# A change to a kernel

A Trainium2 kernel in raw Bass. Each change is traced through the code before it is run; then its result is given, and at the end why.

## The inputs

From the reference program:

~~~python
D_MODEL = 1024
BATCH = 1
SEQ = 512
DEPTH = 2
SC_WIDTH = D_MODEL // 2
SC_KERNEL = 3
MLA_HEADS = 8
MLA_NOPE = 64
MLA_ROPE = 32
MLA_V = 64
MLA_Q_RANK = 384
MLA_KV_RANK = 256
ROPE_BASE = 10000.0
Q_BLOCK = 128
IN_COLS = 3 * SC_WIDTH + MLA_Q_RANK + MLA_KV_RANK + MLA_ROPE
MIX_WIDTH = SC_WIDTH + MLA_HEADS * MLA_V
CONF_KERNEL = 31
CONF_WIDTH = D_MODEL
D_FF = 4 * D_MODEL
N_EVEN = (DEPTH + 1) // 2
N_ODD = DEPTH // 2
EPS = 1e-6
DEPTH_2 = 1
CHUNK = 64
N_META = 16
D_MIX = D_MODEL
D_ATTN = D_MIX // 2
HEAD_DIM = 64
N_HEADS = D_ATTN // HEAD_DIM
D_POOL = D_MIX - D_ATTN
POOL_WINDOWS = (2, 4, 8, 16)
N_POOL_GROUPS = len(POOL_WINDOWS)
POOL_GROUP_DIM = D_POOL // N_POOL_GROUPS
D_IN = 3 * D_ATTN + N_HEADS + D_POOL
D_FF_2 = ((8 * D_MODEL + 3 * 256 - 1) // (3 * 256)) * 256
_drawn_inputs = setup_inputs
def setup_inputs(seed=0):
    out = dict(first_inputs(seed))
    for name, value in second_inputs(seed + 1).items():
        if name != "x":
            out[name + "_2"] = value
    return out
def setup_inputs(seed=0):
    import zlib
    import numpy as np
    out = dict(_drawn_inputs(seed))
    spreads = {}
    factors = {'even_q_norm': 8.0,
     'even_kv_norm': 8.0,
     'odd_b_pw1': 4.906,
     'odd_b_dw': 2.672,
     'odd_ln_b': 5.287,
     'odd_b_pw2': 3.254,
     'meta_tokens_2': 3.384,
     'norm1_w_2': 3.858,
     'q_norm_w_2': 8.0,
     'k_norm_w_2': 8.0,
     'norm2_w_2': 3.206}
    for name, (base, spread) in spreads.items():
        noise = np.random.default_rng([zlib.crc32(name.encode()), seed]).standard_normal(out[name].shape)
        drawn = base * np.exp(spread * noise) if base else spread * noise
        out[name] = __import__('jax').numpy.asarray(drawn.astype(out[name].dtype))
    for name, factor in factors.items():
        out[name] = (out[name] * factor).astype(out[name].dtype)
    return out
~~~

## The kernel

This version passes the check below. Parts that the changes do not touch are left out, as marked.

~~~python
from contextlib import ExitStack
import numpy as np
import concourse.bass as bass
from concourse import mybir
F32 = mybir.dt.float32
F32R = mybir.dt.float32r
I32 = mybir.dt.int32
ALU = mybir.AluOpType
ACT = mybir.ActivationFunctionType
AX = mybir.AxisListType
P = 128
D = 1024
S = 512
KT = D // P
EPS = 1e-6
NEG = -1e30
RING = 4
SLOTS = 8
SCW = 512
# ... lines 20 to 26 stand in the diff
DVE_TAPS = 18
POOL_TAPS = TAPS - PE_TAPS - DVE_TAPS
FF = 4096
CHUNK = 16
NCHUNK = FF // P // CHUNK
META = 16
# ... lines 33 to 35 left out
DECAY_DMAS = HEADS * 2 * 2
# ... lines 37 to 52 left out
BLOCK0, TILE0 = {}, {}
NBLK = NTILE = 0
for _name, _b, _t in _PHASES:
    BLOCK0[_name], TILE0[_name] = NBLK, NTILE
    NBLK += _b
    NTILE += _t
_JOBS = [("x0", KT, D), ("q_lat", 3, QR), ("kv_lat", 2, KVR), ("meta", 1, D), ("m1", KT, D), ("x1", KT, D),
         ("m2", KT, D), ("x2", KT, D), ("ln", KT, D), ("m3", KT, D), ("x3", KT, D), ("m4", KT, D),
         ("x4", KT, D), ("x5", KT, D)]
JOB = {name: i for i, (name, _, _) in enumerate(_JOBS)}
SSQ_ADDS = [sum(t - (name[0] == "x") for name, t, _ in _JOBS[:i + 1]) for i in range(len(_JOBS))]
JOB_D = [d for _, _, d in _JOBS]
OPERANDS = ["x0", "x1", "x2", "ln", "x3", "x4", "x5"]
# ... lines 66 to 75 stand in the diff
for _i, _x in enumerate(PW1):
    PW1_TILE[_x] = _i
    PW1_BLOCK[_x] = _b
    _b += 1
# ... lines 80 to 86 stand in the diff
    with ctx:
        def sb(name, shape, dt=F32):
            return ctx.enter_context(nc.sbuf_tensor(name, shape, dt))
        def sem(name):
            return ctx.enter_context(nc.semaphore(name))
        KB = 1024
# ... lines 93 to 98 left out
        XH = sb("XH", [P, KT, S], F32R)
        XL = sb("XL", [P, KT, S], F32R)
        tmp = sb("tmp", [P, 2, S])
        sqb = sb("sqb", [P, 2, S])
# ... lines 103 to 122 left out
        A = nc.lookup_mloc(arena).addr
        MA = nc.lookup_mloc(m_area).addr
        QH = at("QH", A, 0, [P, HEADS, S], F32R)
        QL = at("QL", A, 16 * KB, [P, HEADS, S], F32R)
        KH = at("KH", A, 32 * KB, [P, HEADS, S], F32R)
        KL = at("KL", A, 48 * KB, [P, HEADS, S], F32R)
# ... lines 129 to 134 left out
        LH = at("LH", A, 64 * KB, [P, 5, S], F32R)
        LL = at("LL", A, 74 * KB, [P, 5, S], F32R)
        trig = at("trig", A, 84 * KB, [P, 2, S])
# ... lines 138 to 143 stand in the diff
        pos_i = at("pos_i", MA, 0, [P, S], I32)
        ang = at("ang", MA, 2 * KB, [P, S])
# ... lines 146 to 149 left out
        U = at("U", A, 0, [P, 2, UW])
# ... lines 151 to 163 left out
        P2H = at("P2H", A, 54 * KB, [P, 2, 5, 2 * P], F32R)
        P2L = at("P2L", A, 64 * KB, [P, 2, 5, 2 * P], F32R)
# ... lines 166 to 178 left out
        PS = ctx.enter_context(nc.psum_tensor("PS", [P, 8, S], F32))
        STAT, RB, HB, META_BANK = 4, 5, 6, 7
# ... lines 181 to 197 left out
        blocks_done = sem("blocks_done")
# ... lines 199 to 211 left out
        angles = sem("angles")
        trig_done = sem("trig_done")
# ... lines 214 to 222 stand in the diff
        inv_sum, p_done = sem("inv_sum"), sem("p_done")
        t_done, ph_done, pl_done, pv_done = sem("t_done"), sem("ph_done"), sem("pl_done"), sem("pv_done")
# ... lines 225 to 235 left out
        heads_done = sem("heads_done")
# ... lines 237 to 242 left out
        UNITS = HEADS * 4
# ... lines 244 to 258 left out
        def _(sp):
# ... lines 260 to 283 left out
            sp.wait_ge(rope_done, 1)
            for src, dst in ((rope_h, KH), (rope_l, KL)):
                by_parity = dst[:].bitcast(F32).rearrange("p (h two) s -> p two h s", two=2)
                for half in range(2):
                    for odd in range(2):
                        row = (0 if odd else NOPE) + half * HALF
                        sp.dma_start(by_parity[row:row + HALF, odd],
                                     src[0:HALF, half].bitcast(F32).unsqueeze(1).broadcast_to((HALF, HEADS // 2, S))
# ... lines 292 to 303 stand in the diff
                for r, cum in ((0, cum_h), (1, cum_l)):
                    for a in range(4):
# ... lines 306 to 315 left out
        def _(pool):
# ... lines 317 to 325 left out
            for half in range(2):
                rows = slice(half * HD, (half + 1) * HD)
                pool.wait_ge(consts, 6 + half)
                pool.memset(headones[rows, rows], 1.0).then_inc(consts, 1)
            def lo_range(a, b):
                def lo(n):
                    pool.wait_ge(w_hi, n + 1)
                    pool.tensor_tensor(wl[:, n % RING], raw[:, n % RING], wh[:, n % RING].bitcast(F32),
                                       ALU.subtract).then_inc(w_lo, 1)
                while a % RING:
                    lo(a)
                    a += 1
                if b // RING > a // RING:
                    with pool.Fori(a // RING, b // RING, 1) as g:
                        for j in range(RING):
                            pool.wait_ge(w_hi, g * RING + (j + 1))
                            pool.tensor_tensor(wl[:, j], raw[:, j], wh[:, j].bitcast(F32), ALU.subtract).then_inc(w_lo, 1)
                for n in range(max(a, b // RING * RING), b):
                    lo(n)
            def zero_rows(parts, blocks, before):
                pool.wait_ge(w_lo, blocks)
                for i, t in enumerate(parts):
                    pool.memset(t[:].bitcast(F32).rearrange("p (h two) s -> p two h s", two=2)[32:64, 1],
                                0.0).then_inc(rows_zero, 1)
                    pool.wait_ge(rows_zero, before + i + 1)
# ... lines 351 to 359 left out
            def add_squares(entry):
                before = SSQ_ADDS[JOB[entry]] - (KT - 1)
                for k in range(1, KT):
# ... lines 363 to 365 left out
                    pool.tensor_tensor(ssq[:], ssq[:], sqb[:, k % 2], ALU.add).then_inc(ssq_adds, 1)
            for n in range(3):
                pool.wait_ge(w_hi, n + 1)
                pool.tensor_tensor(wl[:, n], raw[:, n], wh[:, n].bitcast(F32), ALU.subtract).then_inc(w_lo, 1)
# ... lines 370 to 379 stand in the diff
            add_squares("x1")
            lo_range(BLOCK0["mlp0_up0"] + 4, n0 + 4)
            add_squares("x2")
            done = n0 + 4
            def lo_to(n):
                nonlocal done
                for i in range(done, n):
                    pool.wait_ge(w_hi, i + 1)
                    pool.tensor_tensor(wl[:, i % RING], raw[:, i % RING], wh[:, i % RING].bitcast(F32),
                                       ALU.subtract).then_inc(w_lo, 1)
                done = max(done, n)
# ... lines 391 to 397 left out
            def add_sum(j):
# ... lines 399 to 401 left out
                    pool.tensor_tensor(sum1[:], sum1[:], conv[:, j], ALU.add).then_inc(sum1_done, 1)
                else:
# ... lines 404 to 423 stand in the diff
            add_squares("x3")
            lo_range(BLOCK0["mlp1_up0"] + 4, BLOCK0["w_in_2"] + 4)
            add_squares("x4")
            lo_range(BLOCK0["w_in_2"] + 4, BLOCK0["w_out_2"] + 4)
            normalise(1)
            lo_range(BLOCK0["w_out_2"] + 4, BLOCK0["ffn_up"] + 4)
            add_squares("x5")
            lo_range(BLOCK0["ffn_up"] + 4, NBLK)
        NCONST = 8
        @block.scalar
        def _(sc):
            chain = [0]
            def step(ins):
                chain[0] += 1
                ins.then_inc(act, 1)
                sc.wait_ge(act, chain[0])
            def hi(n):
# ... lines 441 to 444 left out
                if n >= RING:
                    sc.wait_ge(blocks_done, n - RING + 1)
                sc.activation(wh[:, j], raw[:, j], ACT.Copy).then_inc(w_hi, 1)
            def hi_range(a, b):
# ... lines 449 to 452 left out
                if rounds > 1:
                    g0 = a // RING
                    with sc.Fori(g0, g0 + rounds, 1) as g:
                        for j in range(RING):
                            sc.wait_ge(raw_in[j], g * 16 + 16)
                            sc.wait_ge(blocks_done, g * RING + (j - RING + 1))
                            sc.activation(wh[:, j], raw[:, j], ACT.Copy).then_inc(w_hi, 1)
# ... lines 460 to 470 left out
            def keep_r2(entry):
                sc.wait_ge(rb_done, JOB[entry] + 1)
                sc.activation(r2[:], PS[:, RB], ACT.Copy).then_inc(r2_done, 1)
            def operand(entry):
                o = OPN[entry]
                for k in range(KT):
# ... lines 477 to 482 left out
                    sc.activation(XH[:, k], X[:, k], ACT.Copy, scale=ENTRY_GAIN[entry](k)).then_inc(xh, 1)
# ... lines 484 to 491 left out
                    sc.activation(sqb[:, k % 2], X[:, k], ACT.Square).then_inc(squares, 1)
# ... lines 493 to 501 left out
            sc.activation(ident_r[:], ident[:], ACT.Copy).then_inc(consts_r, 1)
            sc.activation(mask_r[:], hexp[:, 0], ACT.Copy).then_inc(consts_r, 1)
# ... lines 504 to 521 left out
            hi_range(15, BLOCK0["up_q"] + 4)
            ev = [0]
            def ev_copy(dst, src, **kw):
                ev[0] += 1
                sc.activation(dst, src, ACT.Copy, **kw).then_inc(ev_hi, 1)
            def heads_hi(dst, phase, t, done):
                b = (TILE0[phase] + t + (2 if phase == "up_q" else 0)) % 4
                sc.wait_ge(blocks_done, done)
                ev_copy(dst[0:NOPE, 2 * t], PS[0:NOPE, b])
                ev_copy(dst[NOPE:P, 2 * t + 1], PS[NOPE:P, b])
# ... lines 532 to 537 stand in the diff
            heads_hi(QH, "up_q", 2, nq + 3)
            heads_hi(QH, "up_q", 3, nq + 3)
            hi(nq + 6)
            for t in range(4):
                heads_hi(KH, "up_kn", t, BLOCK0["up_kn"] + 1)
            hi(nq + 7)
            for t in range(4):
# ... lines 545 to 552 stand in the diff
                for s in range(UNITS + 6):
                    if s < UNITS:
# ... lines 555 to 560 stand in the diff
                    u = s - 3
                    if 0 <= u < UNITS:
                        pair, q = u // 2, slice(P * (u % 2), P * (u % 2) + P)
                        if pair >= 2:
                            sc.wait_ge(pv_done, U0 // 2 + pair - 1)
# ... lines 566 to 573 stand in the diff
                            sc.activation(P2H[0:META, pair % 2, 4, q], small, ACT.Copy).then_inc(act, 1)
                            sc.activation(P2H[:, pair % 2, 0:i + 1, q], main, ACT.Copy).then_inc(ph_done, 1)
                            chain[0] += 1
# ... lines 577 to 586 stand in the diff
            nw = BLOCK0["w_out"]
            hi_range(nq + 9, nw + 8 + 4)
# ... lines 589 to 601 left out
            for i, (kind, j) in enumerate(PW1):
                if kind == "g":
                    sc.wait_ge(gate_z, j + 1)
                    sc.activation(sqb[:, 0], tmp[:, 1], ACT.Sigmoid, bias=col("b_pw1", KT + j)).then_inc(gate_s, 1)
                    sc.wait_ge(u_done, j + 1)
                    if j >= 2:
                        sc.wait_ge(blocks_done, n0 + PW1_BLOCK[("c", j - 2)] + 1)
                    sc.activation(UH[:, j % 2], U[:, j % 2], ACT.Copy).then_inc(uh_done, 1)
                    for t in range(POOL_TAPS):
                        if t == 0:
                            if j >= 2:
                                sc.wait_ge(conv_done, j - 1)
                            dst = acc_p[:, j % 2]
                        else:
                            if j:
                                sc.wait_ge(pool_taps, (j - 1) * (POOL_TAPS - 1) + t)
                            dst = tapped[:, t - 1]
# ... lines 619 to 625 stand in the diff
            for k in range(KT):
                sc.wait_ge(centred, k + 1)
                if k >= 2:
                    sc.wait_ge(ssq_adds, SSQ_ADDS[JOB["x2"]] + k - 1)
                sc.activation(sqb[:, k % 2], conv[:, k], ACT.Square).then_inc(squares, 1)
            root("ln")
            for k in range(KT):
# ... lines 633 to 635 left out
                sc.activation(sqb[:, k % 2], tmp[:, k % 2], ACT.Silu, bias=col("ln_b", k)).then_inc(ln_s, 1)
                sc.wait_ge(ln_s, k + 1)
                sc.activation(XH[:, k], sqb[:, k % 2], ACT.Copy).then_inc(xh, 1)
# ... lines 639 to 660 left out
            def pool_operand(t):
                sc.wait_ge(pooled_done, t + 1)
                sc.activation(pool_h[:, t], pooled[:, t], ACT.Copy).then_inc(pool_hi, 1)
# ... lines 664 to 674 left out
            sc.wait_ge(act, chain[0])
# ... lines 676 to 698 left out
            for t in range(4):
                sc.wait_ge(blocks_done, n0 + 18)
# ... lines 701 to 706 left out
            sc.wait_ge(blocks_done, BLOCK0["ffn_up"])
# ... lines 708 to 714 left out
            def silu(pair):
                sc.wait_ge(gate_z, pair + (KT + 1))
                sc.activation(sqb[:, 0], tmp[:, 0], ACT.Silu).then_inc(gate_s, 1)
# ... lines 718 to 720 left out
            with sc.Fori(1, HT2 // 2, 1) as g:
                for j in range(RING):
# ... lines 723 to 725 left out
                    sc.wait_ge(blocks_done, n - RING + 1)
                    sc.activation(wh[:, slot], raw[:, slot], ACT.Copy).then_inc(w_hi, 1)
# ... lines 728 to 731 left out
        def _(v):
            chain = [0]
            def step(ins):
                chain[0] += 1
                ins.then_inc(dve, 1)
                v.wait_ge(dve, chain[0])
            def sig(ins, s, n):
                ins.then_inc(s, 1)
                v.wait_ge(s, n)
            def tt(out, a, b, op):
                return v.tensor_tensor(out, a, b, op)
# ... lines 743 to 748 left out
            def f(ap):
                return ap.bitcast(F32)
# ... lines 751 to 763 left out
            def operand(entry):
                o, r = OPN[entry], R2N[entry]
                def update(k):
# ... lines 767 to 769 left out
                    tt(X[:, k], X[:, k], tmp[:, k % 2], ALU.add).then_inc(x_new, 1)
                def split(k):
                    v.wait_ge(xh, KT * o + k + 1)
                    stt(XL[:, k], X[:, k], ENTRY_GAIN[entry](k), f(XH[:, k]), ALU.mult, ALU.subtract).then_inc(xl, 1)
# ... lines 774 to 785 left out
            def scaled(dst, T, done, rows=P):
                v.wait_ge(blocks_done, done)
# ... lines 788 to 803 left out
            def square_latent(i):
                step(tt(sqb[:, 0], lat[:, i], lat[:, i], ALU.mult))
                add_squares(sqb[:, 0])
            def norm_latent(i, g):
# ... lines 808 to 825 stand in the diff
            latent(3, False)
            v.wait_ge(pos_in, 16)
# ... lines 828 to 833 left out
            scaled(tmp[:, 0], T0 + 5, n0 + 6)
# ... lines 835 to 840 left out
            scaled(tmp[:, 1], T0 + 6, n0 + 7)
            scaled(gate_c[:, 0], T0 + 7, n0 + 8)
            factor("kv_lat")
            scaled(gate_c[:, 1], T0 + 8, n0 + 9)
            v.wait_ge(rb_done, JOB["kv_lat"] + 1)
# ... lines 846 to 853 stand in the diff
            ssq_n[0] += 1
            sig(v.tensor_reduce(ssq[:, 0:META], meta_n[:].rearrange("p k t -> p t k"), AX.X, ALU.add),
# ... lines 856 to 860 left out
            for i in range(4):
                scaled(sqb[:, 0], T0 + 11 + i, n0 + 12 + i)
                step(tt(gated[:, i, 1:S + 1], sqb[:, 0], gate_c[:, i], ALU.mult))
# ... lines 864 to 874 left out
            for i in range(4):
                scaled(sqb[:, 0], T0 + 15 + i, n0 + 16 + i)
                sig(tt(y_conv[:, i], y_conv[:, i], sqb[:, 0], ALU.mult), y_ready, i + 1)
            lo_n = [0]
            def ev_sub(dst, src, hi_part):
                lo_n[0] += 1
                v.wait_ge(ev_hi, lo_n[0])
                return tt(dst, src, f(hi_part), ALU.subtract)
            def heads_lo(H, L, phase, t):
                b = (TILE0[phase] + t + (2 if phase == "up_q" else 0)) % 4
                ev_sub(L[0:NOPE, 2 * t], PS[0:NOPE, b], H[0:NOPE, 2 * t]).then_inc(ev_lo, 1)
# ... lines 886 to 902 stand in the diff
                    if s < UNITS:
                        v.wait_ge(s_done, U0 + s + 1)
# ... lines 905 to 907 left out
                    if 0 <= u < UNITS:
# ... lines 909 to 911 left out
                    if 0 <= u < UNITS:
                        pair, q = u // 2, slice(P * (u % 2), P * (u % 2) + P)
                        v.wait_ge(ph_done, U0 + u + 1)
                        main, small = turned_area(layer, u)
                        if layer == 0:
# ... lines 917 to 931 stand in the diff
                        tt(XL[rows, y], PS[rows, result_bank(layer, h)], f(XH[rows, y]), ALU.subtract).then_inc(yl_done, 1)
            attention(0)
            def outputs(phase, job, bias=None):
                v.wait_ge(stat_done, JOB[job])
                for m in range(KT):
                    T = TILE0[phase] + m
                    v.wait_ge(blocks_done, BLOCK0[phase] + m + 1)
                    if bias:
                        sig(ts(M[:, m], PS[:, T % 4], bias(m), ALU.add), bank_free, T + 1)
# ... lines 941 to 950 left out
            def mlp(layer, entry, out_job):
                operand(entry)
                v.wait_ge(r2_done, R2N[entry] + 1)
                for c in range(NCHUNK):
# ... lines 955 to 958 left out
                    with v.Fori(0, CHUNK // 4, 1) as g:
                        for j in range(4):
                            T = g * 4 + (T0 + j)
                            own = g * 8 + (base + 2 * j)
                            v.wait_ge(blocks_done, g * 4 + (n0 + j + 1))
                            tt(tmp[:, 0], PS[:, (T0 + j) % 4], r2[:], ALU.mult).then_inc(bank_free, 1)
                            v.wait_ge(bank_free, T + 1)
                            stt(tmp[:, 1], tmp[:, 0], 0.0, tmp[:, 0], ALU.max, ALU.mult).then_inc(dve, 1)
                            v.wait_ge(dve, own + 1)
                            v.tensor_copy(HH[:, g * 4 + j], tmp[:, 1]).then_inc(dve, 1)
                            v.wait_ge(dve, own + 2)
                            tt(HL[:, g * 4 + j], tmp[:, 1], f(HH[:, g * 4 + j]), ALU.subtract).then_inc(hid, 1)
# ... lines 971 to 978 left out
                    with v.Fori(0, KT // 4, 1) as g:
                        for j in range(4):
                            m = g * 4 + j
                            v.wait_ge(blocks_done, g * 8 + (n0 + 2 * j + 2))
# ... lines 983 to 988 left out
                            if last:
                                tt(tmp[:, 0], M[:, m], M[:, m], ALU.mult).then_inc(dve, 1)
                                v.wait_ge(dve, g * 4 + (base + j + 1))
                                tt(ssq[:], ssq[:], tmp[:, 0], ALU.add).then_inc(ssq_adds, 1)
# ... lines 993 to 999 left out
            v.wait_ge(r2_done, R2N["x2"] + 1)
# ... lines 1001 to 1003 left out
            for kind, j in PW1:
# ... lines 1005 to 1008 left out
                elif kind == "g":
                    v.wait_ge(blocks_done, done)
                    tt(tmp[:, 1], PS[:, T % 4], r2[:], ALU.mult).then_inc(gate_z, 1)
# ... lines 1012 to 1016 left out
                    for t in range(PE_TAPS, PE_TAPS + DVE_TAPS):
                        a = acc[:, b, t % 2]
                        w, src = col("w_dw", j * TAPS + t), U[:, b, t:t + S]
                        if t < PE_TAPS + 2:
                            ins = ts(a, src, w, ALU.mult)
                        else:
                            v.wait_ge(dve, chain[0] - (1 if t > PE_TAPS + 2 else 0))
# ... lines 1024 to 1031 left out
                else:
                    v.wait_ge(blocks_done, done)
# ... lines 1034 to 1039 left out
            for k in range(KT + 1):
                if k < KT:
                    stt(conv[:, k], PS[:, HB], -1.0 / D, conv[:, k], ALU.mult, ALU.add).then_inc(centred, 1)
# ... lines 1043 to 1047 left out
            for k in range(KT + 1):
                if k < KT:
                    if k >= 2:
                        v.wait_ge(ln_s, k - 1)
                    stt(tmp[:, k % 2], conv[:, k], col("ln_g", k), PS[:, RB], ALU.mult, ALU.mult).then_inc(ln_z, 1)
                if k:
                    v.wait_ge(xh, KT * OPN["ln"] + k)
                    tt(XL[:, k - 1], sqb[:, (k - 1) % 2], f(XH[:, k - 1]), ALU.subtract).then_inc(xl, 1)
# ... lines 1056 to 1112 left out
            def pool_tile(i):
# ... lines 1114 to 1117 left out
                src, w = u2, 1
                for d in range(i + 1):
                    dst = pool_a[:, d % 2]
# ... lines 1121 to 1167 left out
            with v.Fori(0, HT2 // 2, 1) as g:
                for j in range(2):
# ... lines 1170 to 1182 left out
                    tt(HL[:, p], tmp[:, 1], f(HH[:, p]), ALU.subtract).then_inc(hid, 1)
# ... lines 1184 to 1186 left out
            for m in range(KT):
                v.wait_ge(blocks_done, n0 + 3 * m + 3)
                tt(X[:, m], X[:, m], PS[:, (T0 + m) % 4], ALU.add).then_inc(bank_free, 1)
        @block.tensor
        def _(pe):
# ... lines 1192 to 1197 left out
            def keep_busy(count, out):
                for _ in range(count):
                    pe.matmul(out, ident_r[:], ident_r[:].unsqueeze(1).broadcast_to((P, out.shape[-1] // P, P)),
                              start=True, stop=True)
# ... lines 1202 to 1228 left out
            def tile(n, T, hooks={}, meta_out=None):
# ... lines 1230 to 1240 left out
                ins.then_inc(blocks_done, 1)
            def enter(phase, operand, hook_job=None):
# ... lines 1243 to 1246 left out
                for k in range(KT):
                    pe.wait_ge(xh, x0 + k + 1)
                    pe.wait_ge(xl, x0 + k + 1)
                    for t in range(3):
                        ins = products(PS[:, (T0 + t) % 4], *weight(n0 + t, k), XH[:, k], XL[:, k], k == 0, k == KT - 1)
                        if k == KT - 1:
                            ins.then_inc(blocks_done, 1)
# ... lines 1254 to 1282 left out
            for b in range(3):
                open_block(n0 + b)
                up(n0 + b, 0, T0 + 2 * b, 0, 3)
                up(n0 + b, 3, T0 + 2 * b + 1, 0, 3).then_inc(blocks_done, 1)
# ... lines 1287 to 1290 left out
            ins.then_inc(blocks_done, 1)
# ... lines 1292 to 1299 left out
            ins.then_inc(blocks_done, 1)
            def attention(layer):
                U0, H0 = layer * UNITS, layer * HEADS
                def scores(u):
                    h, i = divmod(u, 4)
                    q = slice(i * P, (i + 1) * P)
                    out = score_area(layer, u)
                    ring = 3 if layer == 0 else 2
# ... lines 1308 to 1313 stand in the diff
                        return
                    rows = slice(64 * (h % 2), 64 * (h % 2) + 64)
                    pair, a, b = h // 2, 32 * (h % 4), h // 4
                    w = P * (i + 1) + META
                    qh, ql, kh, kl = (x[rows, pair] for x in (Q2H, Q2L, K2H, K2L))
# ... lines 1319 to 1324 left out
                def turn(u):
# ... lines 1326 to 1329 left out
                    main, small = turned_area(layer, u)
# ... lines 1331 to 1339 left out
                def values(pair):
                    h, half = divmod(pair, 2)
                    ring = 2 if layer == 0 else 1
                    if half == 0 and h >= ring:
                        pe.wait_ge(yl_done, H0 + h - ring + 1)
                    cols_v = slice(h // 2 * P, h // 2 * P + P)
                    o = PS[:, result_bank(layer, h), half * 2 * P:(half + 1) * 2 * P]
                    keep_busy(W_VALUES[layer], o)
                    pe.wait_ge(pl_done, U0 + 2 * pair + 2)
                    if layer == 0:
                        for k in range(4):
                            ins = products(o, VH[:, k, cols_v], VL[:, k, cols_v], PH[:, pair % 2, k],
                                           PL[:, pair % 2, k], k == 0, k == 3)
                    else:
                        ph, pl = P2H[:, pair % 2], P2L[:, pair % 2]
                        products(o, V2H[0:META, 4, cols_v], V2L[0:META, 4, cols_v], ph[0:META, 4], pl[0:META, 4],
                                 True, False)
                        last = 2 * half + 1
                        for k in range(last + 1):
                            q = slice(P if k == last else 0, 2 * P)
# ... lines 1360 to 1379 stand in the diff
            norm_out("m1")
            def mlp(layer, entry, out_job):
                for c in range(NCHUNK):
# ... lines 1383 to 1385 left out
                    with pe.Fori(1 if c == 0 else 0, CHUNK // 4, 1) as g:
                        for j in range(4):
# ... lines 1388 to 1392 left out
                            ins.then_inc(blocks_done, 1)
                    h0 = (layer * NCHUNK + c) * CHUNK
                    n0, T0 = BLOCK0[f"mlp{layer}_down{c}"], TILE0[f"mlp{layer}_down{c}"]
                    with pe.Fori(0, KT // 4, 1) as g:
                        for j in range(4):
                            pe.wait_ge(bank_free, g * 4 + (T0 + j - 3))
                            for b in range(2):
# ... lines 1400 to 1405 left out
                                ins.then_inc(blocks_done, 1)
# ... lines 1407 to 1410 left out
            for kind, j in PW1[4:]:
# ... lines 1412 to 1418 left out
                for t in range(PE_TAPS):
# ... lines 1420 to 1423 left out
                    if t % SLOTS == SLOTS - 1 or t == PE_TAPS - 1:
                        ins.then_inc(blocks_done, 1)
            keep_busy(W_MEAN, PS[:, META_BANK])
            pe.wait_ge(sum1_done, KT)
            pe.matmul(PS[:, HB], ones[:], sum1[:], start=True, stop=True).then_inc(mean_done, 1)
# ... lines 1429 to 1436 left out
            def head_stat(e):
# ... lines 1438 to 1441 left out
                else:
                    pe.wait_ge(hsd, e)
                    pe.wait_ge(heads_done, e)
# ... lines 1445 to 1472 left out
            ins.then_inc(blocks_done, 1)
# ... lines 1474 to 1477 left out
            for i in range(4):
# ... lines 1479 to 1482 left out
                for kk in range(2):
# ... lines 1484 to 1487 left out
                    for t in range(4):
                        q = slice(t * P, (t + 1) * P)
# ... lines 1490 to 1500 stand in the diff
            pe.wait_ge(yl_done, 2 * HEADS)
            for m in range(KT):
# ... lines 1503 to 1505 left out
            with pe.Fori(1, HT2 // 2, 1) as g:
                for j in range(4):
# ... lines 1508 to 1511 left out
                    ins.then_inc(blocks_done, 1)
            h0 = 2 * NCHUNK * CHUNK
            n0, T0 = BLOCK0["ffn_down"], TILE0["ffn_down"]
            with pe.Fori(0, KT // 4, 1) as g:
                for j in range(4):
                    pe.wait_ge(bank_free, g * 4 + (T0 + j - 3))
                    for b in range(3):
# ... lines 1519 to 1524 left out
                        ins.then_inc(blocks_done, 1)
# ... lines 1526 to 1538 left out
    for half in range(2):
# ... lines 1540 to 1558 left out
    for layer in range(2):
# ... lines 1560 to 1570 left out
    for kind, j in PW1:
# ... lines 1572 to 1582 left out
    n0 = BLOCK0["w_in_2"]
# ... lines 1584 to 1590 left out
    n0 = BLOCK0["w_in_2b"]
# ... lines 1592 to 1652 left out
~~~

## The check

Each version is built for the chip and then run in the instruction-level simulator with its race detector on. The run must end, and the outputs must be finite and agree with the reference within bounds. A version can fail by a data race, a semaphore race, a deadlock, NaN or inf, wrong values, a read of memory that it has not written, or a refusal by the build. The simulator fills memory that was never written with NaN and refuses most reads of bytes that still belong to an earlier tile.

## Change 1, to the kernel above

~~~diff
--- before.py
+++ after.py
@@ -20,7 +20,7 @@
 QR, KVR, ROPE, HEADS, NOPE, DV = 384, 256, 32, 8, 64, 64
 QK = NOPE + ROPE
 HALF = ROPE // 2
-K_ROPE_DMAS, Q_ROPE_DMAS = 2 * 2 * 2, 2 * 2 * HEADS
+K_ROPE_DMAS, Q_ROPE_DMAS = 2 * 2 * 2, 2 * 2
 TAPS = 31
 PAD = TAPS // 2
 PE_TAPS = 8
@@ -66,10 +66,10 @@
 OPN = {name: i for i, name in enumerate(OPERANDS)}
 ENTRIES = ["x0", "x1", "x2", "x3", "x4", "x5"]
 R2N = {name: i for i, name in enumerate(ENTRIES)}
-PW1 = [("a", 0), ("g", 0), ("a", 1), ("g", 1), ("c", 0)]
+PW1 = [("a", 0), ("g", 0), ("a", 1), ("g", 1)]
 for _j in range(2, KT):
-    PW1 += [("a", _j), ("g", _j), ("c", _j - 1)]
-PW1 += [("c", KT - 1)]
+    PW1 += [("a", _j), ("c", _j - 2), ("g", _j)]
+PW1 += [("c", KT - 2), ("c", KT - 1)]
 SQUARES = {name: KT * i for i, name in enumerate(OPERANDS)}
 PW1_BLOCK, PW1_TILE = {}, {}
 _b = 0
@@ -80,7 +80,7 @@
 W_IN_2A = [("q", i) for i in range(4)] + [("f", 0)] + [("u", i) for i in range(4)] + [("k", 0)]
 W_IN_2B = [("k", i) for i in range(1, 4)] + [("v", i) for i in range(4)]
 HEAD_TILE = [TILE0["w_in_2"] + i for i in (0, 1, 2, 3, 9)] + [TILE0["w_in_2b"] + i for i in range(3)]
-W_STAT, W_FACTOR, W_UPDATE, W_MEAN, W_CENTRE, W_VALUES = 10, 3, 16, 24, 48, (4, 4)
+W_STAT, W_FACTOR, W_UPDATE, W_MEAN, W_CENTRE, W_VALUES, W_START = 10, 3, 16, 24, 48, (1, 1), 14
 P_OUT_STEPS = 4
 def build(nc, x_t, meta_t, positions, vectors, weights, out_t):
     ctx = ExitStack()
@@ -138,6 +138,7 @@
         y_conv = at("y_conv", MA, 0, [P, 4, S])
         rope_h = at("rope_h", MA, 8 * KB, [P, 2, S], F32R)
         rope_l = at("rope_l", MA, 12 * KB, [P, 2, S], F32R)
+        q_rope_h, q_rope_l = XH[:, 4:6], XL[:, 4:6]
         prob = at("prob", MA, 0, [P, 4, S])
         PL = at("PL", MA, 8 * KB, [P, 2, 4, 2 * P], F32R)
         M = at("M", MA, 0, [P, KT, S])
@@ -214,9 +215,11 @@
         meta_split = sem("meta_split")
         lat_done = sem("lat_done")
         rope_done = sem("rope_done")
+        y_hi, y_lo = sem("y_hi"), sem("y_lo")
         y_ready = sem("y_ready")
         rows_zero = sem("rows_zero")
-        kpe_in, qpe_in = sem("kpe_in"), sem("qpe_in")
+        kpe_in = sem("kpe_in")
+        qpe_in = [sem(f"qpe_in{h}") for h in range(HEADS)]
         ev_hi = sem("ev_hi")
         ev_lo = sem("ev_lo")
         s_done, neg_max, exp_done = sem("s_done"), sem("neg_max"), sem("exp_done")
@@ -292,12 +295,12 @@
                                      ).then_inc(kpe_in, 16)
             load_range(16, BLOCK0["w_out"] + 4)
             sp.wait_ge(rope_done, 2)
-            for src, dst in ((rope_h, QH), (rope_l, QL)):
-                for half in range(2):
-                    for h in range(HEADS):
+            for h in range(HEADS):
+                for src, dst in ((q_rope_h, QH), (q_rope_l, QL)):
+                    for half in range(2):
                         row = (0 if h % 2 else NOPE) + half * HALF
                         sp.dma_start(dst[row:row + HALF, h].bitcast(F32),
-                                     src[h * HALF:(h + 1) * HALF, half].bitcast(F32)).then_inc(qpe_in, 16)
+                                     src[h * HALF:(h + 1) * HALF, half].bitcast(F32)).then_inc(qpe_in[h], 16)
             load_range(BLOCK0["w_out"] + 4, BLOCK0["w_in_2"] + 14)
             sp.wait_ge(cum_done, 1)
             for b in range(2):
@@ -370,10 +373,13 @@
             add_squares("x0")
             lo_range(3, 5)
             zero_rows((KH, KL), 5, 0)
-            lo_range(5, BLOCK0["up_q"] + 2)
+            lo_range(5, BLOCK0["w_out"])
             pool.wait_ge(y_ready, 4)
-            zero_rows((QH, QL), BLOCK0["up_q"] + 2, 2)
-            lo_range(BLOCK0["up_q"] + 2, BLOCK0["w_out"] + 4)
+            zero_rows((QH, QL), BLOCK0["w_out"], 2)
+            for t in range(4):
+                pool.wait_ge(y_hi, t + 1)
+                pool.tensor_tensor(XL[:, t], y_conv[:, t], XH[:, t].bitcast(F32), ALU.subtract).then_inc(y_lo, 1)
+            lo_range(BLOCK0["w_out"], BLOCK0["w_out"] + 4)
             normalise(0)
             n0 = BLOCK0["pw1"]
             lo_range(BLOCK0["w_out"] + 4, BLOCK0["mlp0_up0"] + 4)
@@ -404,20 +410,20 @@
                     pool.tensor_copy(sum1[:], conv[:, 0]).then_inc(sum1_done, 1)
             for j in range(KT):
                 n = n0 + PW1_BLOCK[("g", j)]
-                lo_to(n + 4)
+                lo_to(n + 5)
                 b = j % 2
                 pool.wait_ge(uh_done, j + 1)
                 if j >= 2:
                     pool.wait_ge(blocks_done, n0 + PW1_BLOCK[("c", j - 2)] + 1)
                 pool.tensor_tensor(UL[:, b], U[:, b], UH[:, b].bitcast(F32), ALU.subtract).then_inc(ul_done, 1)
                 add_taps(j, 1, 3)
-                lo_to(n + 5)
+                lo_to(n + 6)
                 add_taps(j, 3, POOL_TAPS)
                 pool.wait_ge(dve_taps, j + 1)
                 pool.wait_ge(pool_taps, (j + 1) * (POOL_TAPS - 1))
                 pool.tensor_tensor(acc_p[:, b], acc_p[:, b], acc[:, b, 1], ALU.add).then_inc(taps_done, 1)
                 if j:
-                    lo_to(n + 6)
+                    lo_to(min(n + 7, n0 + len(PW1)))
                     add_sum(j - 1)
             add_sum(KT - 1)
             lo_range(done, BLOCK0["mlp1_up0"] + 4)
@@ -532,6 +538,9 @@
             nq = BLOCK0["up_q"]
             sc.wait_ge(y_ready, 4)
             hi(nq + 4)
+            for t in range(4):
+                sc.wait_ge(blocks_done, nq)
+                sc.activation(XH[:, t], y_conv[:, t], ACT.Copy).then_inc(y_hi, 1)
             heads_hi(QH, "up_q", 0, nq + 2)
             heads_hi(QH, "up_q", 1, nq + 2)
             hi(nq + 5)
@@ -545,8 +554,6 @@
                 sc.wait_ge(blocks_done, BLOCK0["up_v"] + 1)
                 ev_copy(VH[:, t], PS[:, (TILE0["up_v"] + t) % 4])
             hi(nq + 8)
-            for t in range(4):
-                ev_copy(XH[:, t], y_conv[:, t])
             def attention(layer):
                 U0, H0 = layer * UNITS, layer * HEADS
                 bufs = 4 if layer == 0 else 3
@@ -555,6 +562,8 @@
                         sc.wait_ge(neg_max, U0 + s + 1)
                         if s >= bufs:
                             sc.wait_ge(t_done, U0 + s - bufs + 1)
+                        if layer == 0 and s == 0:
+                            sc.wait_ge(y_lo, 4)
                         p = prob[:, s % 4] if layer == 0 else prob2[:, s % 3, 0:128 * (s % 4 + 1) + META]
                         sc.activation(p, score_area(layer, s), ACT.Exp, bias=cols[:, s % 4, 0:1],
                                       accum_out=cols[:, s % 4, 1:2]).then_inc(exp_done, 1)
@@ -566,8 +575,6 @@
                         sc.wait_ge(t_done, U0 + u + 1)
                         main, small = turned_area(layer, u)
                         if layer == 0:
-                            if u == 0:
-                                sc.wait_ge(ev_lo, 12)
                             sc.activation(PH[:, pair % 2, :, q], main, ACT.Copy).then_inc(ph_done, 1)
                         else:
                             i = u % 4
@@ -577,10 +584,13 @@
                     if layer == 1 and s % P_OUT_STEPS == 1 and s // P_OUT_STEPS < 4:
                         t = s // P_OUT_STEPS
                         sc.activation(XH[:, 4 + t], p_out(t), ACT.Copy).then_inc(p_out_h, 1)
-                    if s >= 8 and s % 4 == 0:
-                        h = (s - 8) // 4
+                    if s >= 9 and s % 4 == 1:
+                        h = (s - 9) // 4
                         rows = slice(64 * (h % 2), 64 * (h % 2) + 64)
                         sc.wait_ge(pv_done, U0 // 2 + 2 * h + 2)
+                        if layer == 0 and h == 0:
+                            for loaded in qpe_in:
+                                sc.wait_ge(loaded, 16 * Q_ROPE_DMAS)
                         sc.activation(XH[rows, (4 if layer == 0 else 0) + h // 2], PS[rows, result_bank(layer, h)],
                                       ACT.Copy).then_inc(yh_done, 1)
             attention(0)
@@ -619,7 +629,7 @@
                         first = PE_TAPS + DVE_TAPS + t
                         sc.activation(dst, U[:, j % 2, first:first + S], ACT.Copy,
                                       scale=col("w_dw", j * TAPS + first)).then_inc(products_done, 1)
-                upto = n0 + i + 4
+                upto = n0 + i + (5 if kind == "g" else 4)
                 hi_range(done, max(done, upto))
                 done = max(done, upto)
             hi_range(done, BLOCK0["pw2"] + 4)
@@ -808,18 +818,19 @@
                 step(stt(lat[:, i], lat[:, i], g, PS[:, RB], ALU.mult, ALU.mult))
                 step(v.tensor_copy(LH[:, i], lat[:, i]))
                 sig(tt(LL[:, i], lat[:, i], f(LH[:, i]), ALU.subtract), lat_done, i + 1)
-            def rotate(x1, x2, free1=None, free2=None):
+            def rotate(x1, x2, hi_part, lo_part, n, free1=None, free2=None):
                 step(tt(sqb[:, 0], x1, trig[:, 0], ALU.mult))
                 step(tt(sqb[:, 1], x2, trig[:, 1], ALU.mult))
                 step(tt(sqb[:, 0], sqb[:, 0], sqb[:, 1], ALU.subtract))
-                step(v.tensor_copy(rope_h[:, 0], sqb[:, 0]))
-                step(tt(rope_l[:, 0], sqb[:, 0], f(rope_h[:, 0]), ALU.subtract))
+                step(v.tensor_copy(hi_part[:, 0], sqb[:, 0]))
+                step(tt(lo_part[:, 0], sqb[:, 0], f(hi_part[:, 0]), ALU.subtract))
                 step(tt(sqb[:, 0], x2, trig[:, 0], ALU.mult))
                 last = tt(sqb[:, 1], x1, trig[:, 1], ALU.mult)
                 sig(last, bank_free, free1) if free1 else step(last)
                 last = tt(sqb[:, 0], sqb[:, 0], sqb[:, 1], ALU.add)
                 sig(last, bank_free, free2) if free2 else step(last)
-                step(v.tensor_copy(rope_h[:, 1], sqb[:, 0]))
+                step(v.tensor_copy(hi_part[:, 1], sqb[:, 0]))
+                sig(tt(lo_part[:, 1], sqb[:, 0], f(hi_part[:, 1]), ALU.subtract), rope_done, n)
             clear_ssq("q_lat")
             for i in range(3):
                 latent(i, True)
@@ -846,8 +857,7 @@
             for i in range(2):
                 norm_latent(3 + i, col("kv_norm", i))
             v.wait_ge(trig_done, 1)
-            rotate(tmp[:, 0], tmp[:, 1])
-            sig(tt(rope_l[:, 1], sqb[:, 0], f(rope_h[:, 1]), ALU.subtract), rope_done, 1)
+            rotate(tmp[:, 0], tmp[:, 1], rope_h, rope_l, 1)
             v.wait_ge(meta_in, 16)
             step(tt(meta_n[:], meta[:], meta[:], ALU.mult))
             v.wait_ge(stat_done, JOB["meta"])
@@ -886,17 +896,13 @@
                 ev_sub(L[NOPE:P, 2 * t + 1], PS[NOPE:P, b], H[NOPE:P, 2 * t + 1]).then_inc(bank_free, 1)
             T = TILE0["up_q"]
             v.wait_ge(blocks_done, BLOCK0["up_q"] + 1)
-            v.wait_ge(kpe_in, 16 * K_ROPE_DMAS)
-            rotate(PS[:, T % 4], PS[:, (T + 1) % 4], T + 1, T + 2)
-            sig(tt(rope_l[:, 1], sqb[:, 0], f(rope_h[:, 1]), ALU.subtract), rope_done, 2)
+            rotate(PS[:, T % 4], PS[:, (T + 1) % 4], q_rope_h, q_rope_l, 2, T + 1, T + 2)
             for t in range(4):
                 heads_lo(QH, QL, "up_q", t)
             for t in range(4):
                 heads_lo(KH, KL, "up_kn", t)
             for t in range(4):
                 ev_sub(VL[:, t], PS[:, (TILE0["up_v"] + t) % 4], VH[:, t]).then_inc(bank_free, 1)
-            for t in range(4):
-                ev_sub(XL[:, t], y_conv[:, t], XH[:, t]).then_inc(ev_lo, 1)
             def attention(layer):
                 U0, H0 = layer * UNITS, layer * HEADS
                 for s in range(UNITS + 7):
@@ -917,15 +923,17 @@
                             tt(PL[:, pair % 2, :, q], main, f(PH[:, pair % 2, :, q]), ALU.subtract).then_inc(pl_done, 1)
                         else:
                             i = u % 4
-                            step(tt(P2L[0:META, pair % 2, 4, q], small, f(P2H[0:META, pair % 2, 4, q]), ALU.subtract))
+                            chain[0] += 1
+                            tt(P2L[0:META, pair % 2, 4, q], small, f(P2H[0:META, pair % 2, 4, q]),
+                               ALU.subtract).then_inc(dve, 1)
                             tt(P2L[:, pair % 2, 0:i + 1, q], main, f(P2H[:, pair % 2, 0:i + 1, q]),
                                ALU.subtract).then_inc(pl_done, 1)
                     if layer == 1 and s % P_OUT_STEPS == 2 and s // P_OUT_STEPS < 4:
                         t = s // P_OUT_STEPS
                         v.wait_ge(p_out_h, t + 1)
                         tt(XL[:, 4 + t], p_out(t), f(XH[:, 4 + t]), ALU.subtract).then_inc(p_out_l, 1)
-                    if s >= 9 and s % 4 == 1:
-                        h = (s - 9) // 4
+                    if s >= 10 and s % 4 == 2:
+                        h = (s - 10) // 4
                         rows = slice(64 * (h % 2), 64 * (h % 2) + 64)
                         y = (4 if layer == 0 else 0) + h // 2
                         v.wait_ge(yh_done, H0 + h + 1)
@@ -1308,6 +1316,8 @@
                     if u >= ring:
                         pe.wait_ge(exp_done, U0 + u - ring + 1)
                     if layer == 0:
+                        if i == 0:
+                            pe.wait_ge(qpe_in[h], 16 * Q_ROPE_DMAS)
                         rows = slice(0, NOPE + ROPE) if h % 2 == 0 else slice(0, P)
                         products(out, QH[rows, h, q], QL[rows, h, q], KH[rows, h], KL[rows, h],
                                  True, True).then_inc(s_done, 1)
@@ -1360,20 +1370,20 @@
                             ins = products(o[:, q], V2H[:, k, cols_v], V2L[:, k, cols_v], ph[:, k, q], pl[:, k, q],
                                            False, k == last)
                     ins.then_inc(pv_done, 1)
-                for s in range(UNITS + 5):
+                for s in range(UNITS + 6):
                     if s < UNITS:
                         scores(s)
-                    if s >= 6 and s % 2 == 0:
-                        values((s - 6) // 2)
+                    if s >= 7 and s % 2 == 1:
+                        values((s - 7) // 2)
                     if 0 <= s - 3 < UNITS:
                         turn(s - 3)
             pe.wait_ge(bank_free, TILE0["w_out"])
             pe.wait_ge(kpe_in, 16 * K_ROPE_DMAS)
-            pe.wait_ge(qpe_in, 16 * Q_ROPE_DMAS)
             pe.wait_ge(rows_zero, 4)
+            keep_busy(W_START, PS[:, HB])
             attention(0)
             n0, T0 = BLOCK0["w_out"], TILE0["w_out"]
-            pe.wait_ge(ev_lo, 12)
+            pe.wait_ge(y_lo, 4)
             pe.wait_ge(yl_done, HEADS)
             for m in range(KT):
                 tile(n0 + m, T0 + m)
@@ -1490,11 +1500,12 @@
                         products(PS[:, (T0 + 3 + t) % 4], XH[:, k, q], XL[:, k, q], *w, k == 0, k == KT - 1)
                     ins = products(PS[0:META, META_BANK], meta_h[:, k], meta_l[:, k], *w, k == 0, k == KT - 1)
                 ins.then_inc(blocks_done, 1)
+            pe.wait_ge(heads_done, 8)
+            keep_busy(W_START, PS[:, HB])
             pe.wait_ge(decay_in, 16 * DECAY_DMAS)
             pe.wait_ge(consts_r, 2)
             pe.wait_ge(bank_free, T0 + 7)
             pe.wait_ge(v_meta_free, 1)
-            pe.wait_ge(heads_done, 8)
             attention(1)
             n0, T0 = BLOCK0["w_out_2"], TILE0["w_out_2"]
             pe.wait_ge(p_out_l, 4)
~~~

### Trace

1. Hunks in order.
   - `Q_ROPE_DMAS` becomes 4; `PW1` puts `c(j-2)` between `a j` and `g j`.
   - `W_VALUES` (1,1); `W_START` 14.
   - `q_rope_h/l` alias `XH/XL[:, 4:6]`.
   - New `y_hi`, `y_lo`; `qpe_in` becomes eight semaphores.
   - SP: Q rope DMAs go head by head.
   - Pool: low parts up to `w_out` come first; it then zeroes the Q rows and writes `XL[:, 0:4]`.
   - Pool conformer loop: `lo_to` targets each rise by one.
   - ACT: `XH[:, 0:4]` copied early; `y_lo` wait before the first exp; `ev_lo` wait dropped; output copy moves to s%4==1; `upto` is i+5 for "g".
   - DVE: `rotate` gets destinations; `kpe_in` wait and `XL` subtraction dropped; one layer-1 step loses its wait; output moves to s%4==2.
   - PE: per-head `qpe_in` waits, `values` at odd s, `keep_busy(W_START, PS[:, HB])` before both attentions.

2. Is `XH/XL[:, 4:6]` free when DVE writes the Q rope? DVE has passed `v.wait_ge(blocks_done, BLOCK0["up_q"] + 1)`, so the earlier blocks reading x0 have ended; matmuls complete in program order. Later, ACT overwrites `XH[:, 4]` at h=0 only after every `qpe_in` reaches 64. Each head issues 2 sources × 2 halves = 4 DMAs, 4 × 16 = 64. DVE's `XL` write follows `yh_done`, so it inherits that wait.

3. The removed `kpe_in` wait protected `rope_h`, which `PL` also covers (M area, from 8 KB). The Q rotation no longer writes there. `PL` writes follow `ph_done`, which follows `t_done`, which follows PE's `pe.wait_ge(kpe_in, 16 * K_ROPE_DMAS)`. That chain orders the K rope reads before `PL`.

4. `y_conv` shares bytes with `prob`. Pool and ACT read it after `y_ready` 4; the first exp into `prob` waits `y_lo` 4. PE waits `y_lo` 4 before `w_out`, and `y_lo` follows `y_hi`. ACT writes `XH[:, 0:4]` after `blocks_done` nq. Both Pool operands are SBUF.

5. Do ACT and Pool block each other near `up_q`? Pool's low part for block nq+4 needs ACT's `hi(nq + 4)`, issued after `y_ready` 4 and before the `y_hi` copies. `y_hi` then needs only `blocks_done` nq. No printed ACT wait up to these copies points back to Pool's zeroing, so this section proceeds.

6. Attention shift: `values` runs at s=7,9,...,37 in `range(38)`, pairs 0 to 15. ACT's last output is s=37 of 38 trips; DVE's is s=38 of 39. Middle trip: ACT's unit 6 at s=9 waits `pv_done` 2, which PE gives at s=9 before `turn(6)`; that needs `pl_done` 4, units 0 to 3, long issued. Layer 1's `values(2)` at s=11 waits for head 0's `yl_done`, given by DVE at s=10. The counts fit.

7. Layer 1's dropped step wait: the small `P2L` write is followed on the same FIFO engine by the main subtraction carrying `pl_done`. The two write disjoint blocks (4 against 0 to i), and `chain[0]` still counts the increment. The bank `HB` warm-up in layer 1 follows `heads_done` 8. Other users of that bank lie in omitted lines.

8. `PW1` by hand: a0=0, g0=1, a1=2, g1=3, a2=4, c0=5, g2=6, a3=7, c1=8, g3=9, ..., c6=22, c7=23. Twenty-four entries, and `PW1[4:]` now starts at a2. c0 precedes g2, so ACT's wait for `c(j-2)` before `UH[j]` is in PE order.

9. ACT's weight copies in this loop (n0 the start of pw1). After i=1 (g0): `upto` = n0+6, so blocks through 5 are copied. After i=2 (a1): `upto` = n0+2+4 = n0+6, nothing new. After i=3 (g1): `upto` = n0+8, so blocks 6 and 7. That copy stands after g1's whole `for t in range(POOL_TAPS)` loop. POOL_TAPS = 31-8-18 = 5.

10. Pool, j=0, n=n0+1. `lo_to(n + 5)` = n0+6 needs blocks through 5, available after i=1. `UL`, then `add_taps(0, 1, 3)`, adding taps 1 and 2: `pool_taps` = 2. Next `lo_to(n + 6)` = n0+7, whose last trip is `pool.wait_ge(w_hi, n0 + 7)`, that is, ACT's copy of block 6.

11. Can ACT reach block 6? It must finish g1's products, j=1: `sc.wait_ge(pool_taps, (j - 1) * (POOL_TAPS - 1) + t)`, which asks for 1, 2, 3, 4 at t=1..4. At t=3 it needs `pool_taps` 3. Pool gives the third and fourth only in `add_taps(j, 3, POOL_TAPS)`, after the `lo_to(n + 6)` it is stuck in. ACT waits on Pool, and Pool on ACT.

12. Was this so before? The old mid-loop target was `lo_to(n + 5)` = n0+6, last block 5, and the old `upto` at i=2 was n0+6, ahead of g1's products. So the old order has no such circle. The new target depends on two non-g entries after each g; only a1 follows g0.

13. Could ACT have copied block 6 before the loop? The starting `done` is in omitted lines. The old loop's i+4 steps and Pool's own `done = n0 + 4` fit a start of n0+4. Block 6 also waits for `blocks_done` n0+3, blocks 0 to 2, which would make the first trips' `upto` pointless. This is the remaining doubt.

14. Later trips: j=1, n=n0+3: the middle target n0+9 is met at i=5 (c0), `upto` n0+9, before g2's products. The end target n0+10 is met at g2 after Pool's taps for j=1 are complete. The end target of the last, j=7, is capped by `min(n + 7, n0 + len(PW1))`. Only j=0 is caught.

15. Ranking: the ring at j=0 holds on every schedule, because each engine is blocked in its own program order. The race candidates close through steps 2 to 7. The run is expected to stop in the first conformer trip, with ACT waiting on `pool_taps` 3 and Pool on `w_hi` n0+7.

Verdict before the run: it deadlocks (chance of passing: 10 in 100).

### Result

The version passed the check.

## Why change 1 passed

A near version failed with a data race:

~~~text
RaceCondition: Single-core race (core 0)
WRITE(PL_66) without proper synchronization with prior op READ(rope_h_63) that updates qpe_in2 to 16, but this WRITE only waited on qpe_in2 >= 0. The prior op is SDMA packets on HWDGE queue of SP (qSPDynamicHW) engines 0,1,2,3,4,5,6,7,8,9,10,11,12,13,14,15 (#55 on engine 0).
Prior Instruction I-228 :  SP DMACopy out=[dt.float32@QH_49_set+263168:[[4096, 16], [1, 512]]] in=[dt.float32@rope_h_63_set+32768:[[1024, 16], [1, 512]]] queue=qSPDynamicHW mode=Copy oob_is_err=True cce_op=AluOpType.bypass single_packet=False ant_dge_precooked=False  update:S[qpe_in2]+=16
[cut]
~~~

From that version to this one (the hunks that bear on the fault; one other is left out):

~~~diff
--- before.py
+++ after.py
@@ -139,4 +139,5 @@
         rope_h = at("rope_h", MA, 8 * KB, [P, 2, S], F32R)
         rope_l = at("rope_l", MA, 12 * KB, [P, 2, S], F32R)
+        q_rope_h, q_rope_l = XH[:, 4:6], XL[:, 4:6]
         prob = at("prob", MA, 0, [P, 4, S])
         PL = at("PL", MA, 8 * KB, [P, 2, 4, 2 * P], F32R)
@@ -296,5 +297,5 @@
             sp.wait_ge(rope_done, 2)
             for h in range(HEADS):
-                for src, dst in ((rope_h, QH), (rope_l, QL)):
+                for src, dst in ((q_rope_h, QH), (q_rope_l, QL)):
                     for half in range(2):
                         row = (0 if h % 2 else NOPE) + half * HALF
@@ -588,4 +589,7 @@
                         rows = slice(64 * (h % 2), 64 * (h % 2) + 64)
                         sc.wait_ge(pv_done, U0 // 2 + 2 * h + 2)
+                        if layer == 0 and h == 0:
+                            for loaded in qpe_in:
+                                sc.wait_ge(loaded, 16 * Q_ROPE_DMAS)
                         sc.activation(XH[rows, (4 if layer == 0 else 0) + h // 2], PS[rows, result_bank(layer, h)],
                                       ACT.Copy).then_inc(yh_done, 1)
@@ -815,10 +819,10 @@
                 step(v.tensor_copy(LH[:, i], lat[:, i]))
                 sig(tt(LL[:, i], lat[:, i], f(LH[:, i]), ALU.subtract), lat_done, i + 1)
-            def rotate(x1, x2, free1=None, free2=None):
+            def rotate(x1, x2, hi_part, lo_part, n, free1=None, free2=None):
                 step(tt(sqb[:, 0], x1, trig[:, 0], ALU.mult))
                 step(tt(sqb[:, 1], x2, trig[:, 1], ALU.mult))
                 step(tt(sqb[:, 0], sqb[:, 0], sqb[:, 1], ALU.subtract))
-                step(v.tensor_copy(rope_h[:, 0], sqb[:, 0]))
-                step(tt(rope_l[:, 0], sqb[:, 0], f(rope_h[:, 0]), ALU.subtract))
+                step(v.tensor_copy(hi_part[:, 0], sqb[:, 0]))
+                step(tt(lo_part[:, 0], sqb[:, 0], f(hi_part[:, 0]), ALU.subtract))
                 step(tt(sqb[:, 0], x2, trig[:, 0], ALU.mult))
                 last = tt(sqb[:, 1], x1, trig[:, 1], ALU.mult)
@@ -826,5 +830,6 @@
                 last = tt(sqb[:, 0], sqb[:, 0], sqb[:, 1], ALU.add)
                 sig(last, bank_free, free2) if free2 else step(last)
-                step(v.tensor_copy(rope_h[:, 1], sqb[:, 0]))
+                step(v.tensor_copy(hi_part[:, 1], sqb[:, 0]))
+                sig(tt(lo_part[:, 1], sqb[:, 0], f(hi_part[:, 1]), ALU.subtract), rope_done, n)
             clear_ssq("q_lat")
             for i in range(3):
@@ -893,7 +897,5 @@
             T = TILE0["up_q"]
             v.wait_ge(blocks_done, BLOCK0["up_q"] + 1)
-            v.wait_ge(kpe_in, 16 * K_ROPE_DMAS)
-            rotate(PS[:, T % 4], PS[:, (T + 1) % 4], T + 1, T + 2)
-            sig(tt(rope_l[:, 1], sqb[:, 0], f(rope_h[:, 1]), ALU.subtract), rope_done, 2)
+            rotate(PS[:, T % 4], PS[:, (T + 1) % 4], q_rope_h, q_rope_l, 2, T + 1, T + 2)
             for t in range(4):
                 heads_lo(QH, QL, "up_q", t)
~~~

The easiest place to break was the split of `qpe_in` into eight semaphores. PE now waits `pe.wait_ge(qpe_in[h], 16 * Q_ROPE_DMAS)` only at each head's first unit, so head 0's scores, and the `PL` write that follows from them, can run while later heads' DMAs still read their source.

In the near version that source was `rope_h`, at `MA` + 8 KB, where `PL` also starts; `PL` takes 2 × 4 × 256 × 4 bytes = 8 KB and so covers `rope_l` too. The message names that pair: `WRITE(PL_66)` had waited only on `qpe_in2 >= 0` against `READ(rope_h_63)`. Before the change, one full `qpe_in` wait ahead of `attention(0)` protected it.

Here the DMAs read `q_rope_h, q_rope_l = XH[:, 4:6], XL[:, 4:6]`. Those tiles are next overwritten by head outputs, and ACT first runs `for loaded in qpe_in:` with 16 × 4 = 64 each. DVE's `XL` write inherits this through `yh_done`. The K rope, still under `PL`, keeps PE's `kpe_in` wait.

The deciding rule, from the message: an overwrite must be ordered after every DMA read of those bytes, here by the waits on every `qpe_in`. The Trainium skill's DMA page agrees that only the full count shows completion.

On a chip. No chip run of this version is shown, and a pass in the simulator leaves that open.

The trace in hindsight. Steps 11 and 13 went wrong, and so did step 9 where it has ACT copy block 6 only after g1's products; step 12 reads the old order correctly. The need in steps 10 and 11 is counted correctly: Pool wants block 6 (`w_hi` n0+7) before taps 3 and 4. The missing proof is that ACT has not already copied block 6. Step 13 took a start of n0+4 from Pool's `done = n0 + 4`, a different engine's variable, and argued against a higher one because it would make early `upto` values pointless, though it left this as a doubt.

The printed `hi_range(done, max(done, upto))` speaks against that: the old `upto`, n0 + i + 4, rises every trip, so `max` does something only when `done` starts above it. A start of at least n0+7 is likely and legal, since block 6 needs only `blocks_done` n0+3, the three blocks PE's `enter` finishes together. With it no circle forms; the pass rules the stall out, though the start itself is not printed. Step 14's "Only j=0 is caught" falls with it: its counts for later trips hold, but j=0 is not caught either. Step 15 then called the ring certain on every schedule.

Steps 2 and 3 close the real risk, without noting that per-head waits made it acute.

To carry over. When one semaphore over a batch of DMAs is split so that consumers start early, check every buffer sharing bytes with the DMAs' source for a wait on all the parts. Before calling a cross-engine ring certain, check that its counter's start is printed, and read a `max` guard as a sign that it may start ahead.
